# A change to a kernel

A Trainium2 kernel in Tile. Each change is traced through the code before it is run; then its result is given, and at the end why.

## The inputs

From the reference program:

~~~python
D_MODEL = 1024
BATCH = 1
SEQ = 512
DEPTH = 2
CHUNK = 64
N_A_LAYERS = DEPTH // 2
N_B_LAYERS = DEPTH - N_A_LAYERS
HEAD_DIM = 64
N_MIX_HEADS = (3 * D_MODEL // 4) // HEAD_DIM
D_MIX = N_MIX_HEADS * HEAD_DIM
N_MEM_HEADS = 4
D_MEMQ = D_MODEL - D_MIX
N_MEM = 256
LORA_W = 64
LORA_A = 64
LORA_V = 32
LORA_G = 128
LN_X_EPS = 64e-5
RMS_EPS = 1e-6
LEFT_CHUNKS = 8
BAND = (LEFT_CHUNKS + 1) * CHUNK
PAD_LEN = LEFT_CHUNKS * CHUNK
REL_CLIP = 256
REL_TABLE = CHUNK + REL_CLIP
D_FF = 256 * ((8 * D_MODEL // 3 + 255) // 256)
CONV_W = 3
kernel_name = 'hybrid_rwkv7_chunkattn_yoco_mem'
~~~

The reference program's inputs, by name, type and shape:

~~~text
x: float32 [1, 512, 1024]
mem: float32 [1, 256, 1024]
mem_norm: float32 [1024]
ln1: float32 [2, 1024]
ln2: float32 [2, 1024]
w_out: float32 [2, 1024, 1024]
w_mem_kv: float32 [2, 1024, 512]
ffn_in: float32 [2, 1024, 5632]
ffn_conv: float32 [2, 3, 2816]
ffn_conv_b: float32 [2, 2816]
ffn_out: float32 [2, 2816, 1024]
a_w_in: float32 [1, 1024, 2560]
a_mu_rkv: float32 [1, 3, 768]
a_mu_x: float32 [1, 3, 1024]
a_w0: float32 [1, 768]
a_w1: float32 [1, 1024, 64]
a_w2: float32 [1, 64, 768]
a_a0: float32 [1, 768]
a_a1: float32 [1, 1024, 64]
a_a2: float32 [1, 64, 768]
a_g1: float32 [1, 1024, 128]
a_g2: float32 [1, 128, 768]
a_k_k: float32 [1, 768]
a_k_a: float32 [1, 768]
a_r_k: float32 [1, 12, 64]
a_lnx_w: float32 [1, 768]
a_lnx_b: float32 [1, 768]
a_mu_v: float32 [0, 1024]
a_v0: float32 [0, 768]
a_v1: float32 [0, 1024, 32]
a_v2: float32 [0, 32, 768]
ln_kv: float32 [1024]
w_kv: float32 [1024, 1536]
b_w_in: float32 [1, 1024, 1024]
b_rel: float32 [1, 12, 320]
ln_f: float32 [1024]
~~~

## The kernel

This version passes the check below. Parts that the changes do not touch are left out, as marked.

~~~python
import math
from contextlib import ExitStack
import numpy as np
import concourse.bass as bass
import concourse.tile as tile
from concourse import mybir
from concourse._compat import with_exitstack
F32 = mybir.dt.float32
F32R = mybir.dt.float32r
AF = mybir.ActivationFunctionType
ALU = mybir.AluOpType
AX = mybir.AxisListType
I32 = mybir.dt.int32
PSUM = bass.MemoryType.PSUM
P = 128
S = 512
KD = 8
NPAIR = 6
NFF = 22
NMEM = 256
NCH = 8
RMS_EPS = 1e-6
LN_X_EPS = 64e-5
_VEC = [
# ... lines 25 to 29 left out
    ("cw0_0", 22), ("cw1_0", 22), ("cw2_0", 22), ("cb_0", 22),
    ("cw0_1", 22), ("cw1_1", 22), ("cw2_1", 22), ("cb_1", 22),
]
VOFF = {}
_o = 0
for _n, _c in _VEC:
    VOFF[_n] = (_o, _c)
    _o += _c
NVEC = _o
_CST = [("ident", 128), ("ones_d", 2), ("blk1", 128), ("blkc", 128), ("hs1", 2), ("hsm", 2),
        ("m1", 128), ("i64", 64), ("x0", 256)]
NCST0 = 130
COFF = {}
_o = 0
for _n, _c in _CST:
    COFF[_n] = (_o, _c)
    _o += _c
NCST = _o
def _constants():
    f = np.float32
    c = np.zeros((P, NCST), f)
    def put(name, a):
        o, n = COFF[name]
        c[:, o:o + n] = a
    i = np.arange(P)
    same = (i[:, None] // 64) == (i[None, :] // 64)
    put("ident", np.eye(P, dtype=f))
    put("ones_d", np.full((P, 2), 1.0 / 1024, f))
    put("blk1", same.astype(f))
    hs = ((i[:, None] // 64) == np.arange(2)[None, :]).astype(f)
    put("hs1", hs)
    put("hsm", hs / f(64))
    put("blkc", np.eye(P, dtype=f) - same.astype(f) / f(64))
    s = (i % 64)[:, None]
    t = np.arange(64)[None, :]
    put("m1", np.concatenate([(s < t), (s <= t)], axis=1).astype(f))
    put("i64", (s == t).astype(f))
    put("x0", (np.arange(32)[None, None, :] == 4 * np.arange(8)[None, :, None] + (i // 32)[:, None, None])
        .astype(f).reshape(P, 256))
    return c
def weave(gens, tc=None):
    live = [[g[0], float(g[1]), 0.0, 0.0, g[2] if len(g) > 2 else 0, None] for g in gens]
    now = 0.0
    while live:
        free = [e for e in live if e[5] is None or e[5]()]
        ready = [e for e in free if e[3] <= now]
        if not ready:
            now = min(e[3] for e in free)
            continue
        e = min(ready, key=lambda x: (x[1] <= 0, x[2] / (x[1] or 1.0)))
        e[5] = None
        try:
            with tc.high_priority(e[4]) if e[4] else ExitStack():
                y = next(e[0])
        except StopIteration:
            live.remove(e)
            continue
        if callable(y):
            e[5] = y
            continue
        cost, wait = y if isinstance(y, tuple) else (y, 0)
        now += cost
        e[2] += cost
        e[3] = now + wait
@with_exitstack
def trunk_kernel(ctx, tc, A, out):
    nc = tc.nc
    PE, V, SC, GP = nc.tensor, nc.vector, nc.scalar, nc.gpsimd
    cp = ctx.enter_context(tc.tile_pool(name="cp", bufs=1))
    wp = ctx.enter_context(tc.tile_pool(name="wp", bufs=3))
    dp = ctx.enter_context(tc.tile_pool(name="dp", bufs=1, space=bass.MemoryType.DRAM))
    banks = {}
    def open_banks(stack, **n):
        for k, b in n.items():
            banks[k] = stack.enter_context(tc.tile_pool(name="ps" + k, bufs=b, space=PSUM))
    open_banks(ctx, D=2)
    cst = cp.tile([P, NCST0], F32, name="cst")
    cs2 = []
    vec = cp.tile([P, NVEC], F32, name="vec")
    r1h = cp.tile([P, KD, S], F32R, name="r1h")
    r1l = cp.tile([P, KD, S], F32R, name="r1l")
    acc = cp.tile([P, S], F32, name="acc")
    rho = cp.tile([P, S], F32, name="rho")
    rc = cp.tile([P, 4], F32, name="rc")
    def C(name, lo=0, n=None):
        o, w = COFF[name]
        t, o = (cst, o) if o < NCST0 else (cs2[0], o - NCST0)
        return t[:, o + lo:o + lo + (w if n is None else n)]
    def Vc(name, i):
        return vec[:, VOFF[name][0] + i:VOFF[name][0] + i + 1]
    def ps_d(shape=(P, S)):
        return banks["D"].tile(list(shape), F32, name="psd", tag="psd")
    def ps_s(shape=(P, S)):
        return banks["S"].tile(list(shape), F32, name="pss", tag="pss")
    def ps_l(shape=(P, S)):
        return banks["L"].tile(list(shape), F32, name="psl", tag="psl")
    def ps_f(shape=(P, S)):
        return banks["F"].tile(list(shape), F32, name="psf", tag="psf")
    def ups():
        return ps_s((P, 8, 64))
    def open_tmp(stack, n):
        banks["tmp"] = stack.enter_context(tc.tile_pool(name="ep", bufs=n))
    def tmp(dt=F32, shape=(P, S)):
        return banks["tmp"].tile(list(shape), dt, name="tmp", tag="tmp")
    lo_on = [0]
    def split_w(raw, n, src=None):
        hi = wp.tile([P, 1024], F32R, name="whi", tag="whi")
        lo = wp.tile([P, 1024], F32R, name="wlo", tag="wlo")
        SC.copy(hi[:, :n], raw)
        if src is not None:
            SC.activation(lo[:, :n], raw, AF.Copy, scale=-1.0)
            GP.dma_start(lo[:, :n], src, accum_op=ALU.add)
        else:
            V.tensor_tensor(lo[:, :n], raw, hi[:, :n], op=ALU.subtract)
        return hi, lo
    def load_w(src, n=1024):
        raw = wp.tile([P, 1024], F32, name="wraw", tag="wraw", bufs=2)
        nc.sync.dma_start(raw[:, :n], src)
        return split_w(raw[:, :n], n, src if lo_on[0] else None)
    def mm3(ps, wh, wl, ah, al, start, stop):
        PE.matmul(ps, wh, ah, start=start, stop=False)
        PE.matmul(ps, wh, al, start=False, stop=False)
        PE.matmul(ps, wl, ah, start=False, stop=stop)
    K8 = list(range(8))
    def dense(ps, units, act, order=None, start=True, stop=True):
        ks = [(w, j, k) for w, kk in units for j, k in enumerate(kk)]
        if order is not None:
            ks = [next(q for q in ks if q[2] == k) for k in order]
        for n, ((wh, wl), j, k) in enumerate(ks):
            ah, al = act(k)
# ... lines 160 to 167 left out
    def run(g):
        for y in g:
            assert not callable(y) or y()
    def pair_of(h_, l_):
        return lambda k: (h_[:, k], l_[:, k])
    def split_to(h_, l_, src):
        SC.copy(h_, src)
        V.tensor_tensor(l_, src, h_, op=ALU.subtract)
    def rsqrt_small(pool, a, n):
        r = pool.tile([P, 8], F32, name="rsq", tag="rsq")
        q = pool.tile([P, 8], F32, name="rsq2", tag="rsq2")
        V.tensor_scalar(r[:, :n].bitcast(I32), a.bitcast(I32), -0.5, 1597463007.0, op0=ALU.mult, op1=ALU.add)
        for _ in range(3):
            V.tensor_tensor(q[:, :n], r[:, :n], r[:, :n], op=ALU.mult)
            V.scalar_tensor_tensor(q[:, :n], q[:, :n], -0.5, a, op0=ALU.mult, op1=ALU.mult)
            V.scalar_tensor_tensor(r[:, :n], q[:, :n], 1.5, r[:, :n], op0=ALU.add, op1=ALU.mult)
        return r
    def norm_tile(src, m, gain, h_, l_):
        sq = acc if m == 0 else tmp()
        SC.activation(sq[:], src, AF.Square)
        if m:
            V.tensor_tensor(acc[:], acc[:], sq[:], op=ALU.add)
        if gain is not None:
            scaled_split(src, m, gain, h_, l_)
    def scaled_split(src, m, gain, h_, l_):
        SC.activation(h_[:, m], src, AF.Copy, scale=Vc(gain, m))
        V.scalar_tensor_tensor(l_[:, m], src, Vc(gain, m), h_[:, m], op0=ALU.mult, op1=ALU.subtract)
    def norm_rho(acc_, rho_, n=4, rc_=None):
        run(norm_steps(acc_, rho_, n, rc_))
    def norm_steps(acc_, rho_, n=4, rc_=None):
        ps = ps_s()
        for t in range(n):
            PE.matmul(ps[:, 2 * t:2 * t + 2], acc_[:, t * P:(t + 1) * P], C("ones_d"), start=True, stop=True)
        a = cp.tile([P, 8], F32, name="rha", tag="rha")
        V.tensor_scalar(a[:, :n], ps[:, 0:2 * n:2], RMS_EPS, None, op0=ALU.add)
        r = rsqrt_small(cp, a[:, :n], n)
        if rc_ is not None:
            V.tensor_copy(rc_[:, :n], r[:, :n])
        yield 0
        bc = tmp()
        V.tensor_copy(bc[:, :n * P].rearrange("p (t c) -> p t c", c=P), r[:, :n].unsqueeze(2).to_broadcast([P, n, P]))
        pt = ps_s()
        for t in range(n):
            PE.transpose(pt[:, t * P:(t + 1) * P], bc[:, t * P:(t + 1) * P], C("ident"))
        SC.copy(rho_, pt[:, :n * P])
    def mem_attention(l, score, cost, dst, pr_tile, pt_tile):
        prs, pts = {}, {}
        def rows(f, hh):
            st = cp.tile([P, 16], F32, name="mst", tag="mst", bufs=2)
            for q2 in range(2):
                pp_ = prs[f, hh, q2] = pr_tile(hh, q2)
                ps = ps_s()
                for qq in range(2):
                    score(ps[:, qq * 256:(qq + 1) * 256], f, hh, slice((q2 * 2 + qq) * P, (q2 * 2 + qq + 1) * P))
                yield cost
                V.tensor_reduce(st[:, q2 * 2:q2 * 2 + 2], ps[:].rearrange("p (a b) -> p a b", a=2),
                                axis=AX.X, op=ALU.max, negate=True)
                for qq in range(2):
                    qt = q2 * 2 + qq
# ... lines 227 to 233 left out
        def turn(f, hh):
            for kt in range(2):
                ps = ps_s()
                for qt in range(4):
                    o = (qt % 2) * 256 + kt * P
                    PE.transpose(ps[:, qt * P:(qt + 1) * P], prs[f, hh, qt // 2][:, o:o + P], C("ident"))
                yield 430
                t_ = pts[f, hh, kt] = pt_tile(f, hh, kt)
                SC.copy(t_, ps[:])
        def values(f):
            pso = ps_s()
            for kt in range(2):
                for hh in range(2):
                    hs = slice(hh * 64, hh * 64 + 64)
                    PE.matmul(pso[hs, :], vm[l][:, kt, (f * 2 + hh) * 64:(f * 2 + hh + 1) * 64], pts[f, hh, kt],
                              start=kt == 0, stop=kt == 1)
            yield 1720
            dst(f, pso)
# ... lines 252 to 261 left out
    def mem_cost(score):
        return 2 * (2 * (2 * score + 2 * 430) + 1720)
    def out_ahead(l, act, order, n, pre):
        for m in range(n):
            w = load_w(A["w_out"][l, m])
            ps = ps_d()
            pre.append((w, ps))
            yield from dense(ps[:], [(w, K8)], act, order=order, stop=False)
# ... lines 270 to 283 left out
    SEVEN = [j for j in range(4, 18) if j % 3 != 0]
    HT = (slice(0, 256), slice(256, 512))
    def ffn(l, hp, ih, il, h_, l_, xT, after, last=None):
        f3h = hp.tile([P, NFF - 8, S], F32R, name="f3h")
        f3l = hp.tile([P, NFF - 8, S], F32R, name="f3l")
        xd = dp.tile([KD, P, S], F32, name="xd", tag="xd", bufs=2)
        act = pair_of(ih, il)
        def hid(j):
            return (h_[:, j], l_[:, j]) if j < 8 else (f3h[:, j - 8], f3l[:, j - 8])
        def low(k):
            return (f3h, f3l)[k // 2][:, 10 + 2 * (k % 2):12 + 2 * (k % 2)]
        def high(k):
            return xh[0][:, 2 * k:2 * k + 2]
        xh = []
        def B(r, c):
            return lambda k: (ih[:, 4 * r + k, HT[c]], il[:, 4 * r + k, HT[c]])
        def T(n):
            n -= 1
            return lambda k: (high(k)[:, n // 2, HT[n % 2]], low(k)[:, n // 2, HT[n % 2]])
        def sums(k):
            u, w = tmp(), tmp()
            for t_, q in ((u, k), (w, k + 4)):
                nc.sync.dma_start(t_[:], xd[q])
                SC.activation(t_[:], t_[:], AF.Copy, scale=Vc(f"ln2_{l}", q))
            t12, t34 = tmp(), tmp()
            V.tensor_tensor(t12[:, HT[0]], u[:, HT[1]], u[:, HT[0]], op=ALU.subtract)
            V.tensor_tensor(t34[:, HT[0]], w[:, HT[1]], u[:, HT[1]], op=ALU.subtract)
            V.tensor_tensor(t12[:, HT[1]], w[:, HT[1]], t12[:, HT[0]], op=ALU.subtract)
            V.tensor_tensor(t34[:, HT[1]], w[:, HT[0]], t12[:, HT[1]], op=ALU.subtract)
            for n, t_ in enumerate((t12, t34)):
                split_to(high(k)[:, n], low(k)[:, n], t_[:])
        def gated(j, g, v):
            c = tmp()
            SC.activation(c[:], g[:], AF.Identity, scale=Vc(f"cw2_{l}", j), bias=Vc(f"cb_{l}", j))
            V.scalar_tensor_tensor(c[:, 1:S], g[:, 0:S - 1], Vc(f"cw1_{l}", j), c[:, 1:S], op0=ALU.mult, op1=ALU.add)
            V.scalar_tensor_tensor(c[:, 2:S], g[:, 0:S - 2], Vc(f"cw0_{l}", j), c[:, 2:S], op0=ALU.mult, op1=ALU.add)
            SC.activation(c[:], c[:], AF.Gelu)
            V.tensor_tensor(c[:], v, c[:], op=ALU.mult)
            split_to(*hid(j), c[:])
        def eight(j):
# ... lines 324 to 335 left out
            gated(j, g, pv[:])
        def prod(ps, w, o, a, start=True):
            wh, wl = w
            for k in range(4):
                ws = slice(o + k * P, o + k * P + P)
                ah, al = a(k)
                PE.matmul(ps, wh[:, ws], ah, start=start and k == 0, stop=False, skip_group_check=not start)
                PE.matmul(ps, wh[:, ws], al, start=False, stop=False, skip_group_check=not start)
            for k in range(4):
                PE.matmul(ps, wl[:, o + k * P:o + k * P + P], a(k)[0], start=False, stop=k == 3,
                          skip_group_check=not start)
        def own(name, n):
            return tuple(hp.tile([P, n], F32R, name=name + q, tag=name + q) for q in "hl")
        def split2(w, raw):
            split_to(w[0][:], w[1][:], raw)
            return w
        def seven(j):
            rv = wp.tile([P, 1024], F32, name="wraw", tag="wraw", bufs=2)
            rg = hp.tile([P, 1024], F32, name="rg", tag="rg", bufs=2)
# ... lines 355 to 389 left out
        xh.append(mid.tile([P, KD, S], F32R, name="xh", tag="xT"))
        rest = None
        for j in range(NFF):
# ... lines 393 to 405 left out
            if j == SEVEN[-1] + 1:
                xT = mid.tile([P, KD, S], F32, name="xT", tag="xT")
# ... lines 408 to 424 left out
    HS = (top, bot)
    mid = ctx.enter_context(tc.tile_pool(name="mid", bufs=1))
    xT = mid.tile([P, KD, S], F32, name="xT", tag="xT")
# ... lines 428 to 431 left out
    open_banks(actx, S=4, L=2)
    open_tmp(actx, 6)
    lp = actx.enter_context(tc.tile_pool(name="lp", bufs=1))
    cs2.append(lp.tile([P, NCST - NCST0], F32, name="cs2"))
    kmT0 = lp.tile([P, 2, NMEM], F32, name="kmT0")
    vm0 = lp.tile([P, 2, 256], F32, name="vm0")
    vm = {0: vm0}
    kv1 = dp.tile([2, P, 2, 256], F32, name="kv1", tag="kv1")
    gsh = lp.tile([P, S], F32R, name="gsh")
    gsl = lp.tile([P, S], F32R, name="gsl")
    zw = lp.tile([P, S], F32R, name="zw")
    E = lp.tile([P, NCH, 65], F32, name="E")
    Tts = [lp.tile([P, NCH, 64], F32, name=f"Tt{n_}") for n_ in range(3)]
    om = lp.tile([P, 18], F32, name="om")
    blk1 = lp.tile([P, P], F32R, name="blk1")
    zs = lp.tile([P, S], F32R, name="zs")
    kneg = lp.tile([P, 6], F32, name="kneg")
    oka, kah = (lp.tile([P, 6], F32, name=n_) for n_ in ("oka", "kah"))
    aw0h = lp.tile([P, 12], F32, name="aw0h")
    kp = actx.enter_context(tc.tile_pool(name="kp", bufs=1))
    def kt_(name, shape=(P, S), bufs=None, dt=F32):
        if bufs is None:
            return kp.tile(list(shape), dt, name=name, tag=name)
        return kp.tile(list(shape), dt, name=name, tag=name, bufs=bufs)
    def flat(t, n):
        return t[:].rearrange("p a b c -> p (a b c)").rearrange("p (m s) -> p m s", m=n)
    def bc8(ap):
        return ap.unsqueeze(1).to_broadcast([P, 8, 64])
    def lora_load(idx):
        raw = wp.tile([P, 1024], F32, name="wraw", tag="wraw", bufs=2)
        nc.sync.dma_start(raw[:], A["lora"][idx])
        return raw
    nc.sync.dma_start(vec, A["vec"])
    xs = [kt_("Lr", (P, 32, 32))[:].rearrange("p a b -> p (a b)").rearrange("p (m s) -> p m s", m=2),
          kt_("MQ", (P, 8, 128))[:].rearrange("p a b -> p (a b)").rearrange("p (m s) -> p m s", m=2)]
    xs += [flat(kt_("AR", (P, NCH, 2, 64), bufs=2), 2) for _ in range(2)]
    lraw = []
    for q in range(4):
# ... lines 470 to 474 left out
    lraw.append(lora_load(1))
    memT = [flat(kt_("VT", (P, 3, NCH, 64), bufs=2), 6)[:, 0:4] for _ in range(2)]
    for u in range(2):
        nc.sync.dma_start(memT[u], A["memT"][:, 4 * u:4 * u + 4])
# ... lines 479 to 484 left out
    hact = pair_of(r1h, r1l)
    mh, ml = (flat(kt_("ML", (P, 2, NCH, 192), bufs=2), 12)[:, 0:8].bitcast(F32R) for _ in range(2))
    macc = kt_("W", (P, 8, 64))[:].rearrange("p c t -> p (c t)")
    mrc = lp.tile([P, 4], F32, name="mrc")
    def lora_split(idx, raw):
        w = split_w(raw[:], 1024)
        mraw = xT[:, 3 * idx:3 * idx + 2].rearrange("p m s -> p (m s)")
        r3 = raw[:].rearrange("p (k f) -> p k f", k=8)
        m3 = mraw.rearrange("p (k f) -> p k f", k=8)
        for nm, lo, hi_ in ([("mux_w", 0, 64), ("mux_a", 64, 128)] if idx == 0 else [("mux_g", 0, 128)]):
            o, n = VOFF[nm]
            V.tensor_tensor(m3[:, :, lo:hi_], r3[:, :, lo:hi_],
                            vec[:, o:o + 8].unsqueeze(2).to_broadcast([P, 8, hi_ - lo]), op=ALU.mult)
        return w, split_w(mraw, 1024)
    for m in range(KD):
        scaled_split(xs[m // 2][:, m % 2], m, "ln1_0", r1h, r1l)
        if m == 1:
            lw = lora_split(0, lraw[0])
    for m in range(KD):
        sq = acc if m == 0 else tmp()
        SC.activation(sq[:], xs[m // 2][:, m % 2], AF.Square)
        if m:
            V.tensor_tensor(acc[:], acc[:], sq[:], op=ALU.add)
    norm_rho(acc, rho[:])
    GP.memset(acc[:], 1.0)
    GP.memset(acc[:, 0:S:64], 0.0)
    V.tensor_copy(blk1[:], C("blk1"))
    o_ = VOFF["mu_r"][0]
    V.tensor_scalar(om[:], vec[:, o_:o_ + 18], -1.0, 1.0, op0=ALU.mult, op1=ALU.add)
    o_ = VOFF["k_k"][0]
    V.tensor_scalar(kneg[:], vec[:, o_:o_ + 6], -1.0, None, op0=ALU.mult)
    o_ = VOFF["k_a"][0]
    V.tensor_scalar(oka[:], vec[:, o_:o_ + 6], -0.5, 1.0, op0=ALU.mult, op1=ALU.add)
    V.tensor_scalar(kah[:], vec[:, o_:o_ + 6], 0.5, None, op0=ALU.mult)
    o_ = VOFF["a0"][0]
    V.tensor_scalar(aw0h[:], vec[:, o_:o_ + 12], 0.5, None, op0=ALU.mult)
    def lora_pair(idx, w, wm):
# ... lines 522 to 527 left out
        V.tensor_tensor(z[:], pa[:], rho[:], op=ALU.mult)
        V.tensor_tensor(z[:], z[:], b_[:], op=ALU.subtract)
        V.tensor_tensor(z[:, 1:S], z[:, 1:S], b_[:, 0:S - 1], op=ALU.add)
        if idx == 0:
            SC.activation(z[0:64, :], z[0:64, :], AF.Tanh)
            SC.copy(zw[0:64, :], z[0:64, :])
            SC.copy(zs[64:128, :], z[64:128, :])
            V.tensor_tensor(zw[64:128, :], z[0:64, :], zw[0:64, :], op=ALU.subtract)
            V.tensor_tensor(zs[0:64, :], z[64:128, :], zs[64:128, :], op=ALU.subtract)
        else:
            SC.activation(z[:], z[:], AF.Tanh, scale=0.5)
            V.tensor_scalar(z[:], z[:], 0.5, 0.5, op0=ALU.mult, op1=ALU.add)
            split_to(gsh[:], gsl[:], z[:])
    def mem_kv():
        norm = norm_steps(macc[:, :NMEM], macc[:, NMEM:], 2, mrc)
        yield next(norm)
        for l in range(2):
            km, vm_ = (kmT0, vm0) if l == 0 else (tmp(F32, (P, 2, 256)) for _ in range(2))
            for f in range(2):
                w = load_w(A["w_memk"][l, f])
# ... lines 548 to 552 left out
            for u in range(2):
                wh, wl = load_w(A["w_memv"][l, u])
                for j in range(4):
                    k = u * 4 + j
                    for t in range(2):
                        ws = slice(j * 256, (j + 1) * 256)
                        ts = slice(t * P, (t + 1) * P)
                        pt = ps[t][:, :256]
                        PE.matmul(pt, mh[:, k, ts], wh[:, ws], start=k == 0, stop=False)
                        PE.matmul(pt, ml[:, k, ts], wh[:, ws], start=False, stop=False)
                        PE.matmul(pt, mh[:, k, ts], wl[:, ws], start=False, stop=k == 7)
                    yield 650
            for t in range(2):
                SC.activation(vm_[:, t], ps[t][:, :256], AF.Copy, scale=mrc[:, t:t + 1])
            if l:
                nc.sync.dma_start(kv1[0], km)
                nc.sync.dma_start(kv1[1], vm_)
    MEMKV_COST = 2 * (16 * 648 + 8 * 650) + 600
    def c3(ap):
        return ap.rearrange("p (c t) -> p c t", c=NCH)
    I64 = COFF["i64"][0] - NCST0
    def head_rsqrt(sq, sel, fix, bank):
        ps = bank()
        for t in range(4):
            PE.matmul(ps[:, 2 * t:2 * t + 2], sq[:, t * P:(t + 1) * P], C(sel), start=True, stop=True)
        a = kt_("hra", (P, 8), bufs=2)
        fix(a[:], ps[:, 0:8])
        r = rsqrt_small(kp, a[:], 8)
        yield 700, 3000
        bc = tmp()
        V.tensor_copy(bc[:].rearrange("p (g c) -> p g c", c=64), r[:].unsqueeze(2).to_broadcast([P, 8, 64]))
        pt = bank()
        for t in range(4):
            PE.transpose(pt[:, t * P:(t + 1) * P], bc[:, t * P:(t + 1) * P], C("ident"))
        yield pt
    U = [(c, h, HS[h], HS[1 - h]) for c in range(NCH) for h in range(2)]
    MC = 16 * 80
    def prepare(i, T):
        if i > 1:
            lo_on[0] = 1
        T["w"] = load_w(A["wA"][i * 3 + 1])
        wa = kt_("wa", (P, 2, P))
        for h in range(2):
            nc.sync.dma_start(wa[HS[h]], A["wa2"][i].rearrange("p (a f) -> p a f", a=2))
        wah = kt_("wah", (P, 2, P), dt=F32R)
        wal = kt_("wal", (P, 2, P), dt=F32R)
        split_to(wah[:], wal[:], wa[:])
        pz = ps_s()
        pa = ps_s()
        PE.matmul(pz[:], wah[:, 0], zw[:], start=True, stop=False)
        PE.matmul(pa[:], wah[:, 1], zs[:], start=True, stop=False)
        PE.matmul(pz[:], wal[:, 0], zw[:], start=False, stop=True)
        PE.matmul(pa[:], wal[:, 1], zs[:], start=False, stop=True)
        yield 860
        sig = tmp()
# ... lines 608 to 611 left out
        def proj(j, nm, nxt):
            w = T.pop("w")
            if nm == "r":
                lo_on[0] = int(i > 0)
            if nxt is not None:
                T["w"] = load_w(A["wA"][i * 3 + nxt])
            ps = ps_d()
            yield from dense(ps[:], [(w, K8)], hact)
            p_ = tmp()
            V.tensor_tensor(p_[:], ps[:], rho[:], op=ALU.mult)
            d = vs[i % 2] if nm == "v" else kt_("krv", bufs=2)[:]
            SC.activation(d, p_[:], AF.Copy, scale=om[:, j * 6 + i:j * 6 + i + 1])
            V.scalar_tensor_tensor(d[:, 1:S], p_[:, 0:S - 1], Vc("mu_" + nm, i), d[:, 1:S], op0=ALU.mult, op1=ALU.add)
            T[nm] = d
        dE = kt_("dE", (P, NCH), bufs=3)
        Ei = kt_("Ei")
        KB = KBs[i % 2]
        AR = kt_("AR", (P, NCH, 2, 64), bufs=2)
        Tt = Tts[i % 3]
        bon = kt_("bon", bufs=3)
        kn = kt_("kn")
        kh = kt_("kh")
        def decay():
            cum = tmp()
            V.tensor_tensor_scan(cum[:], acc[:], sig[:], 0.0, op0=ALU.mult, op1=ALU.add)
            SC.activation(E[:, :, 1:65], c3(cum[:]), AF.Exp, scale=-math.exp(-0.5))
            SC.copy(dE[:], E[:, :, 64])
            SC.activation(Ei[:], cum[:], AF.Exp, scale=math.exp(-0.5))
            yield 0
        def keys():
            k = T["k"]
            SC.activation(kn[:], k, AF.Copy, scale=kneg[:, i:i + 1])
            sq = tmp()
            SC.activation(sq[:], kn[:], AF.Square)
            hr = head_rsqrt(sq, "hs1", lambda o, p: V.tensor_scalar(o, p, 1e-24, None, op0=ALU.max), ps_s)
            yield next(hr)
            pr_ = next(hr)
            V.tensor_tensor(kn[:], kn[:], pr_[:], op=ALU.mult)
            V.tensor_tensor(AR[:, :, 0, :], c3(kn[:]), E[:, :, 0:64], op=ALU.mult)
            b = tmp()
            V.scalar_tensor_tensor(b[:], th[:], 1.0, kn[:], op0=ALU.add, op1=ALU.mult)
            V.scalar_tensor_tensor(KB[:, :, 1, :], c3(b[:]), -0.5, c3(Ei[:]), op0=ALU.mult, op1=ALU.mult)
            f = tmp()
            SC.activation(f[:], th[:], AF.Identity, scale=kah[:, i:i + 1], bias=oka[:, i:i + 1])
            V.tensor_tensor(kh[:], k, f[:], op=ALU.mult)
            V.tensor_tensor(KB[:, :, 0, :], c3(kh[:]), c3(Ei[:]), op=ALU.mult)
            yield 430
            psl = ups()
            for c, h, ap, vp in U:
                PE.matmul(psl[ap, c], AR[ap, c, 0], KB[ap, c, 1], start=True, stop=True)
            Lc = kt_("Lc", (P, NCH, 32))
            d1 = dp.tile([4, NCH, 32, 32], F32, name="d1", tag="d1", bufs=2)
            for u in range(4):
                rw = slice(u * 32, u * 32 + 32)
                SC.copy(Lc[rw], psl[rw, :, u % 2 * 32:u % 2 * 32 + 32])
                nc.sync.dma_start(d1[u].rearrange("c i s -> i c s"), Lc[rw])
            SC.copy(KB[:, :, 2, :], KB[:, :, 0, :])
            Lr = kt_("Lr", (P, 32, 32))
            for g in range(4):
                nc.sync.dma_start(Lr[g * 32:g * 32 + 32], d1[:].rearrange("u c i s -> (u c) i s"))
            X = kt_("Xs", (P, 8, 32))
            V.tensor_copy(X[:].rearrange("p m i -> p (m i)"), C("x0"))
            for q in range(31):
                k, n = q // 4 + 1, 31 - q
                L1 = Lr[:, q + 1:, q:q + 1]
                if k <= 2:
                    for m in range(k):
                        V.scalar_tensor_tensor(X[:, m, q + 1:], L1[:, :, 0], X[:, m, q:q + 1], X[:, m, q + 1:],
                                               op0=ALU.mult, op1=ALU.add)
                    continue
                u = kt_("Xu", (P, 80))
                uv = u[:, 0:k * n].rearrange("p (m i) -> p m i", i=n)
                V.tensor_tensor(uv, L1.rearrange("p i o -> p o i").to_broadcast([P, k, n]),
                                X[:, 0:k, q:q + 1].to_broadcast([P, k, n]), op=ALU.mult)
                V.tensor_tensor(X[:, 0:k, q + 1:], X[:, 0:k, q + 1:], uv, op=ALU.add)
            d2 = dp.tile([4, NCH, 8, 4, 32], F32, name="d2", tag="d2", bufs=2)
            for g in range(4):
                nc.sync.dma_start(d2[:, :, :, g, :].rearrange("u c m i -> (u c) m i"), X[g * 32:g * 32 + 32])
            for u in range(4):
                rw = slice(u * 32, u * 32 + 32)
                nc.sync.dma_start(Tt[rw, :, u % 2 * 32:u % 2 * 32 + 32], d2[u].rearrange("c m g i -> (m g) c i"))
            yield MC
        def bonus():
# ... lines 695 to 698 left out
            rkh, rkl = tmp(F32R), tmp(F32R)
            split_to(rkh[:], rkl[:], rk[:])
            yield 0
            pb = ps_s()
            PE.matmul(pb[:], blk1[:], rkh[:], start=True, stop=False)
            PE.matmul(pb[:], blk1[:], rkl[:], start=False, stop=True)
            T["pb"] = pb
            yield 430
        kk, bo = keys(), bonus()
        at = {1: decay(), 7: kk, 8: kk, 10: kk, 12: bo}
        for n, y in enumerate(chain(proj(1, "k", 0), proj(0, "r", 2), proj(2, "v", None))):
            yield y
            if n + 1 in at:
                y = next(at[n + 1])
                if y:
                    yield y
        yield 0, 1500
        yield next(bo)
        V.tensor_tensor(bon[:], T["pb"][:], T["v"], op=ALU.mult)
        T.update(KB=KB, AR=AR, dE=dE, bon=bon, Tt=Tt)
    PREP_COST = 24 * 648 + 860 + 700 + 430 + MC + 430
    def front(i, T):
        v, KB, AR, Tt = c3(T["v"]), T["KB"], T["AR"], T["Tt"]
        ML = kt_("ML", (P, 2, NCH, 192), bufs=2)
        for c4 in range(2):
            ps = [ps_s((P, 4, 128)) for _ in range(2)]
            for c in range(4):
                cc = c4 * 4 + c
                for h in range(2):
                    PE.matmul(ps[h][:, c], KB[HS[h], cc, 1 - h:3 - h].rearrange("p s t -> p (s t)"),
                              AR[HS[h], cc].rearrange("p s t -> p (s t)"), start=True, stop=True)
            for h in range(2):
                V.tensor_tensor(ML[:, h, c4 * 4:c4 * 4 + 4, 0:128], ps[h][:],
                                C("m1").unsqueeze(1).to_broadcast([P, 4, 128]), op=ALU.mult)
            yield 1000
        Rq = kt_("Rq", (P, 8, 64), bufs=2)
        SC.copy(Rq[:], AR[:, :, 1, :])
        VT = kt_("VT", (P, 3, NCH, 64), bufs=2)
        def rows_kb():
            ps = [ups(), ups()]
            for c in range(8):
                for h in range(2):
                    PE.transpose(ps[h][:, c], KB[HS[h], c, 1 - h:3 - h].rearrange("p s t -> p (s t)"),
                                 cs2[0][HS[h], I64:I64 + 64])
            for h in range(2):
                SC.copy(ML[:, h, :, 128:192], ps[h][:])
        def rows_av():
            ps = [ups(), ups()]
            for c in range(8):
                for h in range(2):
                    PE.matmul(ps[h][HS[h], c], AR[HS[h], c, 0], cs2[0][HS[h], I64:I64 + 64], start=True, stop=True)
                for h in range(2):
                    PE.matmul(ps[h][HS[1 - h], c], v[HS[h], c], C("blkc", h * 64, 64)[HS[h]], start=True, stop=True)
            for h in range(2):
                SC.copy(VT[:, h], ps[h][:])
# ... lines 754 to 758 left out
    FRONT_COST = 2 * 1000 + 1000 + 800
    def own_tiles():
        return (kt_("W", (P, 8, 64)), kt_("MQ", (P, 8, 128)), kt_("X", (P, 8, 32)), kt_("Tl", (P, NCH, 32)),
                kt_("g2h", (P, P), dt=F32R), kt_("g2l", (P, P), dt=F32R), ps_l)
    def other_tiles():
        ar = kt_("AR", (P, NCH, 2, 64), bufs=2)[:].rearrange("p c s t -> p (c s t)")
        part = lambda o, n: ar[:, o:o + 8 * n].rearrange("p (c t) -> p c t", c=8)
        mq = kt_("Lr", (P, 32, 32))[:].rearrange("p a b -> p (a b)").rearrange("p (c t) -> p c t", c=8)
        g = kt_("Xs", (P, 2, P), dt=F32R)
        return part(0, 64), mq, part(512, 32), part(768, 32), g[:, 0], g[:, 1], ps_d
    def back(i, T, dst, tiles=own_tiles, go=None):
        Rq, dE, bon, ML, VT, Tt = (T[n] for n in ("Rq", "dE", "bon", "ML", "VT", "Tt"))
        W, MQ, X5, Tl, g2h, g2l, bank = tiles()
        g2 = tmp(F32, (P, P)) if go is not None else kt_("g2", (P, P))
        nc.sync.dma_start(g2, A["g2"][i])
        split_to(g2h[:], g2l[:], g2[:])
        for lo in (slice(0, 32), slice(64, 96)):
            V.transpose(Tl[lo], Tt[lo, :, 0:32])
        ps = ups()
        for c, h, ap, vp in U:
            lo, hi_ = slice(h * 64, h * 64 + 32), slice(h * 64 + 32, h * 64 + 64)
            PE.matmul(ps[hi_, c, 0:32], ML[lo, h, c, 32:64], Tl[lo, c], start=True, stop=True,
                      tile_position=(h * 64, h * 64 + 32))
        for h in range(2):
            hi_ = slice(h * 64 + 32, h * 64 + 64)
            SC.copy(X5[hi_], ps[hi_, :, 0:32])
        yield 650
        ps = ups()
        for c, h, ap, vp in U:
            PE.matmul(ps[ap, c], ML[vp, h, c, 0:64], VT[vp, h, c], start=True, stop=True)
        SC.copy(VT[:, 2], ps[:])
        yield MC
        ps = ups()
        for c, h, ap, vp in U:
            lo, hi_ = slice(h * 64, h * 64 + 32), slice(h * 64 + 32, h * 64 + 64)
            PE.matmul(ps[lo, c, 0:32], X5[hi_, c], Tt[hi_, c, 32:64], start=True, stop=True,
                      tile_position=(h * 64 + 32, h * 64))
        for h in range(2):
            lo = slice(h * 64, h * 64 + 32)
            SC.copy(Tt[lo, :, 32:64], ps[lo, :, 0:32])
        yield 650, 400
        for c4 in (slice(0, 4), slice(4, 8)):
            ps = ps_s((P, 4, 2, 64))
            for c in range(c4.start, c4.stop):
                for h in range(2):
                    PE.matmul(ps[HS[h], c % 4], Tt[HS[h], c], VT[HS[h], h:3:2 - h, c], start=True, stop=True)
            SC.copy(W[:, c4], ps[:, :, 0])
            for h in range(2):
                SC.copy(VT[HS[h], h, c4], ps[HS[h], :, 1])
            yield 1100
        G, St = VT[:, 2], W
        yield 0, 300
        for c4 in (slice(0, 4), slice(4, 8)):
            ps = ps_s((P, 4, 128))
            for c in range(c4.start, c4.stop):
                for h in range(2):
                    PE.matmul(ps[HS[h], c % 4], W[HS[h], c], ML[HS[h], h, c, 64:192], start=True, stop=True)
            V.tensor_tensor(MQ[:, c4, 64:128], ps[:, :, 64:128], C("i64").unsqueeze(1).to_broadcast([P, 4, 64]), op=ALU.add)
            V.tensor_tensor(MQ[:, c4, 0:64], ps[:, :, 0:64], Rq[:, c4], op=ALU.add)
            yield 1100
        psg = ups()
        for c, h, ap, vp in U:
            PE.matmul(psg[ap, c], ML[:, h, c, 128:192], VT[:, h, c], start=True, stop=True)
        V.tensor_tensor(G, psg[:], dE[:].unsqueeze(2).to_broadcast([P, NCH, 64]), op=ALU.mult)
        SC.copy(St[:, 1], G[:, 0])
        yield MC
        psc = bank((P, 8, 64))
        psy = bank((P, 8, 64))
        for c in range(8):
            for h in range(2):
                PE.matmul(psy[HS[h], c], VT[:, h, c], ML[:, h, c, 64:128], start=c == 0, stop=False)
        yield 1700
        for c in range(8):
            if 0 < c < 7:
                for h in range(2):
                    PE.matmul(psc[HS[h], c], MQ[HS[h], c, 64:128], St[HS[h], c], start=True, stop=True)
                V.scalar_tensor_tensor(St[:, c + 1], psc[:, c], dE[:, c:c + 1], G[:, c], op0=ALU.mult, op1=ALU.add)
                yield 150
            if c:
                for h in range(2):
                    PE.matmul(psy[HS[h], c], St[HS[h], c], MQ[HS[h], c, 0:64], start=False, stop=c == 7)
                yield 150, (600 if c < 7 else 0)
        yc = tmp()
        SC.copy(yc[:], psy[:].rearrange("p c t -> p (c t)"))
        T["state"] = True
        sq = tmp()
        SC.activation(sq[:], yc[:], AF.Square)
        yield 0, 1700
        hr = head_rsqrt(sq, "hsm", lambda o, p: V.tensor_scalar(o, p, LN_X_EPS, None, op0=ALU.add), ps_s)
        yield next(hr)
        pr_ = next(hr)
        if go is not None:
            yield go
        pg = ps_s() if i == NPAIR - 1 else ps_l()
        mm3(pg[:], g2h[:], g2l[:], gsh[:], gsl[:], True, True)
        V.tensor_tensor(yc[:], yc[:], pr_[:], op=ALU.mult)
        V.scalar_tensor_tensor(yc[:], yc[:], Vc("lnx_w", i), bon[:], op0=ALU.mult, op1=ALU.add)
        dst(i, yc, pg)
        yield 1080
    BACK_COST = 2 * 650 + 2 * MC + 4 * 1100 + 1700 + 6 * 150 + 7 * 150 + 700 + 1080
    mixd = dp.tile([4, P, S], F32, name="mixd", tag="mixd")
    def dst_mix(i, yc, pg):
        V.scalar_tensor_tensor(yc[:], yc[:], Vc("lnx_b", i), pg[:], op0=ALU.add, op1=ALU.mult)
        if i < 4:
            nc.sync.dma_start(mixd[i], yc[:])
        else:
            split_to(r1h[:, i], r1l[:, i], yc[:])
    def q_mem(src, act, qm):
        for f in range(2):
            w = load_w(src(f))
            ps = ps_d()
            yield from dense(ps[:], [(w, K8)], act)
            V.scalar_tensor_tensor(qm[f], ps[:], 0.125, rho[:], op0=ALU.mult, op1=ALU.mult)
    def dst_mem(f, pso):
        SC.copy(r1h[:, 6 + f], pso[:])
        V.tensor_tensor(r1l[:, 6 + f], pso[:], r1h[:, 6 + f], op=ALU.subtract)
    def flush_mix():
        for m in range(4):
            t_ = tmp()
            nc.sync.dma_start(t_[:], mixd[m])
            split_to(r1h[:, m], r1l[:, m], t_[:])
            yield 1
    def chain(*gs_):
        for g in gs_:
            yield from g
    def lora_one():
        yield from lora_pair(1, *lora_split(1, lraw[1]))
# ... lines 886 to 888 left out
    for _ in range(3):
        next(first)
    for m in range(KD):
        sq = macc[:, :NMEM] if m == 0 else tmp()[:, :NMEM]
        SC.activation(sq, memT[m // 4][:, m % 4], AF.Square)
        if m:
            V.tensor_tensor(macc[:, :NMEM], macc[:, :NMEM], sq, op=ALU.add)
    for m in range(KD):
        src = memT[m // 4][:, m % 4]
        SC.activation(mh[:, m], src, AF.Copy, scale=Vc("mem_norm", m))
        V.scalar_tensor_tensor(ml[:, m], src, Vc("mem_norm", m), mh[:, m], op0=ALU.mult, op1=ALU.subtract)
    weave([(first, .981 * PREP_COST), (chain(lora_one(), mem_kv()), 16 * 648 + MEMKV_COST)])
    act1 = hact
# ... lines 902 to 910 left out
    def score_a(ps, f, hh, qc):
        PE.matmul(ps, qmA[f][HS[hh], qc], kmT0[HS[hh], f], start=True, stop=True)
# ... lines 913 to 915 left out
    def told(g, n):
        yield from g
        over.add(n)
    AHEAD = [0, 1, 2, 3, 6, 7, 4]
    NA = 4
# ... lines 921 to 938 left out
    def later(ns):
        yield 0, ns
# ... lines 941 to 952 left out
    mid2 = ctx.enter_context(tc.tile_pool(name="mid2", bufs=1))
    r2h = mid2.tile([P, KD, S], F32R, name="r2h")
    r2l = mid2.tile([P, KD, S], F32R, name="r2l")
    act2 = pair_of(r2h, r2l)
    fctx = ExitStack()
    open_banks(fctx, S=2, F=4)
# ... lines 959 to 961 left out
    with fctx:
        hp = fctx.enter_context(tc.tile_pool(name="hpA", bufs=1))
        xT = ffn(0, hp, r2h, r2l, r1h, r1l, xT, lambda xT, m: norm_tile(xT[:, m], m, "ln1_1", r2h, r2l))
        norm_rho(acc, rho[:], 4, rc)
    with ExitStack() as bctx:
        open_banks(bctx, S=6)
        open_tmp(bctx, 4)
        bp = bctx.enter_context(tc.tile_pool(name="bp", bufs=1))
        ap_ = bctx.enter_context(tc.tile_pool(name="ap", bufs=2))
        mixb = dp.tile([KD, P, S], F32, name="mixb", tag="mixb")
        kmT1, vm1 = (bp.tile([P, 2, 256], F32, name=n_) for n_ in ("kmT1", "vm1"))
# ... lines 973 to 975 left out
        def put_aside(m, src):
            t_ = tmp()
            SC.copy(t_[:], src)
            nc.sync.dma_start(mixb[m], t_[:])
        def take_back(*ms):
            for m in ms:
                yield lambda: (m if m < 4 else f"m{m - 6}") in done
                t_ = tmp()
                nc.sync.dma_start(t_[:], mixb[m])
                split_to(r2h[:, m], r2l[:, m], t_[:])
                yield 1
# ... lines 987 to 989 left out
        LAG = 3
        UNITS = [0, 1, "m0", "m1", 2, 3, 4, 5]
        def after_unit(i, n):
            at = UNITS.index(i) - n
            return lambda: at < 0 or UNITS[at] in done
        def q_proj(i, T, unit=None):
            yield after_unit(i if unit is None else unit, 3)
            w = load_w(A["wB"][i])
            ps = ps_d()
            yield from dense(ps[:], [(w, K8)], act2)
            q = tmp()
            V.scalar_tensor_tensor(q[:], ps[:], 0.125, rho[:], op0=ALU.mult, op1=ALU.mult)
            qs = ap_.tile([P, 2, S], F32R, name="qs", tag="qs", bufs=3)
            for h in range(2):
                SC.copy(qs[HS[h], h], q[HS[h]])
                V.tensor_tensor(qs[HS[1 - h], h], q[HS[h]], qs[HS[h], h], op=ALU.subtract)
            T["q"] = qs
        def k_proj(i, T):
# ... lines 1008 to 1013 left out
            ks = ap_.tile([P, 2, S], F32R, name="ks", tag="ks")
            kl = ap_.tile([P, 2, S], F32R, name="kl", tag="kl")
# ... lines 1016 to 1022 left out
        def v_proj(g):
            yield lambda: g < 2 or 2 * g - 3 in done
            vS[g] = ap_.tile([P, 4, 256], F32, name="vS", tag="vS")
# ... lines 1026 to 1039 left out
        def attention(i, T):
            yield lambda: "k" in T and i // 2 in vS
            qs, (ks, kl) = T["q"], T["k"]
            big = [ap_.tile([P, S], F32, name="big", tag="big", bufs=3) for hh in range(2)]
# ... lines 1044 to 1046 left out
            pts = [ap_.tile([P, 4, S], F32, name="ptT", tag="ptT", bufs=3) for hh in range(2)]
            sbs = {}
            def rows(hh, qt):
                n = (qt + 1) * P
                st = ap_.tile([P, 4], F32, name="st", tag="st", bufs=6)
# ... lines 1052 to 1056 left out
                sb = sbs[hh, qt] = ap_.tile([P, S], F32, name="sb", tag="sb", bufs=4)
# ... lines 1058 to 1062 left out
            def turn(hh, qt):
                n = (qt + 1) * P
                pst_ = ps_s()
                for kt in range(qt + 1):
                    PE.transpose(pst_[:, kt * P:(kt + 1) * P], sbs[hh, qt][:, kt * P:(kt + 1) * P], C("ident"))
                yield n * 0.85
                SC.copy(pts[hh][:, 0:qt + 1, qt * P:(qt + 1) * P], pst_[:, :n].rearrange("p (a b) -> p a b", b=P))
# ... lines 1070 to 1088 left out
        ATT_COST = 2 * 1280 * 1.7 + 2300
# ... lines 1090 to 1093 left out
        def pt_tile(f, hh, kt):
            if f not in ptB:
                ptB[f] = ap_.tile([P, 4, S], F32, name="ptT", tag="ptT", bufs=3)
            return ptB[f][:, hh * 2 + kt]
        Tm = [{}, {}]
        def mem_qk(f):
            yield from q_proj(6 + f, Tm[f], f"m{f}")
            yield after_unit(f"m{f}", 2)
            ks = ap_.tile([P, 2, S], F32R, name="ks", tag="ks")
            kl = ap_.tile([P, 2, S], F32R, name="kl", tag="kl")
            for h in range(2):
                SC.copy(ks[HS[h], h, :NMEM], kmT1[HS[h], f])
                SC.copy(ks[HS[1 - h], h, :NMEM], kmT1[HS[h], f])
                for rows_ in HS:
                    V.tensor_tensor(kl[rows_, h, :NMEM], kmT1[HS[h], f], ks[HS[h], h, :NMEM], op=ALU.subtract)
            Tm[f]["k"] = ks, kl
        def score_b(ps, f, hh, qc):
            ks, kl = Tm[f]["k"]
            PE.matmul(ps, Tm[f]["q"][:, hh, qc], ks[:, hh, :NMEM], start=True, stop=False)
            PE.matmul(ps, Tm[f]["q"][:, hh, qc], kl[:, hh, :NMEM], start=False, stop=True)
        def dst_memb(f, pso):
            put_aside(6 + f, pso[:])
            done.add(f"m{f}")
        def wait_for(c):
            yield c
        memB = mem_attention(1, score_b, 430, dst_memb,
                             lambda hh, q2: ap_.tile([P, S], F32, name="sb", tag="sb", bufs=4), pt_tile)
        pre = []
        att = [attention(i, Tb[i]) for i in range(NPAIR)]
        weave([(chain(*att[:2], wait_for(lambda: "k" in Tm[1]), memB, *att[2:]), NPAIR * ATT_COST + mem_cost(430)),
               (chain(*qk(1), mem_qk(0), mem_qk(1), v_proj(1), *qk(2), *qk(3), v_proj(2), q_proj(4, Tb[4]),
                      q_proj(5, Tb[5]), k_proj(4, Tb[4]), take_back(0, 1, 2, 6, 7), k_proj(5, Tb[5]), take_back(3),
                      out_ahead(1, act2, [0, 1, 2, 6, 7, 3], 2, pre)),
                1.05 * (6 * 16 * 648 + 2 * 32 * 324 + 12 * 648))])
    with ExitStack() as fctx:
        open_banks(fctx, S=2, F=4)
        open_tmp(fctx, 6)
        hp = fctx.enter_context(tc.tile_pool(name="hpB", bufs=1))
        out_proj(1, act2, "ln2_1", r1h, r1l, xT, [0, 1, 2, 6, 7, 3, 4, 5], pre, [0, 1, 2, 6, 7, 3])
        norm_rho(acc, rho[:])
        def after(xT, m):
            norm_tile(xT[:, m], m, None, None, None)
            SC.activation(xT[:, m], xT[:, m], AF.Copy, scale=Vc("ln_f", m))
        def finish(us, hid, xT):
            m = KD - 1
            hts = (slice(0, 256), slice(256, 512))
            def half(u):
                ps = pss[u] = ps_d((P, 256))
                yield from dense(ps[:], us, lambda k: tuple(t[:, hts[u]] for t in hid(k)))
            def store(u):
# ... lines 1144 to 1155 left out
                for g in range(0, KD, 4):
                    o = wp.tile([P, 1024], F32, name="wraw", tag="wraw", bufs=2)
# ... lines 1158 to 1166 left out
def _wtile(w, nf=P):
    nk = w.shape[0] // P
    nm = w.shape[1] // nf
    return np.ascontiguousarray(w.reshape(nk, P, nm, nf).transpose(2, 1, 0, 3).reshape(nm, P, nk * nf))
def _vtile(w):
    n = w.shape[1] // 256
    return np.ascontiguousarray(w.reshape(2, 4, P, n, 256).transpose(3, 0, 2, 1, 4).reshape(n, 2, P, 1024))
def _cols(v):
    return v.reshape(-1, P).T
def layout(i):
    g = {k: np.asarray(v) for k, v in i.items()}
    A = {}
# ... lines 1179 to 1193 left out
    wa = _wtile(g["a_w_in"][0])
# ... lines 1195 to 1216 left out
def kernel(**inputs):
# ... lines 1218 to 1221 left out
    A = layout(inputs)
    nc = _bacc.Bacc("TRN2", target_bir_lowering=False, num_devices=1)
    arrays, aps = {}, {}
    for name, a in A.items():
        arrays[f"in_{name}_dram"] = a
        aps[name] = nc.dram_tensor(f"in_{name}_dram", a.shape, _mybir.dt.from_np(a.dtype), kind="ExternalInput").ap()
    out = nc.dram_tensor("out_0_dram", (P, KD, S), F32, kind="ExternalOutput").ap()
# ... lines 1229 to 1234 left out
~~~

## The check

Each version is built for the chip and then run in the instruction-level simulator with its race detector on. The run must end, and the outputs must be finite and agree with the reference within bounds. A version can fail by a data race, a semaphore race, a deadlock, NaN or inf, wrong values, a read of memory that it has not written, or a refusal by the build. The simulator fills memory that was never written with NaN and refuses most reads of bytes that still belong to an earlier tile. Tile gives a tile its slot at its first write; tiles of one tag take their slots in the order in which the code first writes them, while other ready work may be reordered; a deadlock over slots is found when the kernel is built.

## Change 1, to the kernel above

~~~diff
--- before.py
+++ after.py
@@ -36,7 +36,7 @@
     VOFF[_n] = (_o, _c)
     _o += _c
 NVEC = _o
-_CST = [("ident", 128), ("ones_d", 2), ("blk1", 128), ("blkc", 128), ("hs1", 2), ("hsm", 2),
+_CST = [("ident", 128), ("ones_d", 2), ("blk1", 128), ("blkc", 128), ("hsel", 48), ("hput", 256),
         ("m1", 128), ("i64", 64), ("x0", 256)]
 NCST0 = 130
 COFF = {}
@@ -56,9 +56,10 @@
     put("ident", np.eye(P, dtype=f))
     put("ones_d", np.full((P, 2), 1.0 / 1024, f))
     put("blk1", same.astype(f))
-    hs = ((i[:, None] // 64) == np.arange(2)[None, :]).astype(f)
-    put("hs1", hs)
-    put("hsm", hs / f(64))
+    j = np.arange(48)[None, :]
+    put("hsel", ((j >= 16) & (j < 32) & ((j // 8) % 2 == i[:, None] // 64)).astype(f))
+    j = np.arange(256)[None, :]
+    put("hput", (i[:, None] % 32 == 16 * (j // 128) + 8 * (j % 128 // 64)).astype(f))
     put("blkc", np.eye(P, dtype=f) - same.astype(f) / f(64))
     s = (i % 64)[:, None]
     t = np.arange(64)[None, :]
@@ -174,8 +175,8 @@
         SC.copy(h_, src)
         V.tensor_tensor(l_, src, h_, op=ALU.subtract)
     def rsqrt_small(pool, a, n):
-        r = pool.tile([P, 8], F32, name="rsq", tag="rsq")
-        q = pool.tile([P, 8], F32, name="rsq2", tag="rsq2")
+        r = pool.tile([P, 8 if n <= 8 else n], F32, name="rsq", tag="rsq")
+        q = pool.tile([P, 8 if n <= 8 else n], F32, name="rsq2", tag="rsq2")
         V.tensor_scalar(r[:, :n].bitcast(I32), a.bitcast(I32), -0.5, 1597463007.0, op0=ALU.mult, op1=ALU.add)
         for _ in range(3):
             V.tensor_tensor(q[:, :n], r[:, :n], r[:, :n], op=ALU.mult)
@@ -571,20 +572,29 @@
     def c3(ap):
         return ap.rearrange("p (c t) -> p c t", c=NCH)
     I64 = COFF["i64"][0] - NCST0
-    def head_rsqrt(sq, sel, fix, bank):
-        ps = bank()
-        for t in range(4):
-            PE.matmul(ps[:, 2 * t:2 * t + 2], sq[:, t * P:(t + 1) * P], C(sel), start=True, stop=True)
-        a = kt_("hra", (P, 8), bufs=2)
-        fix(a[:], ps[:, 0:8])
-        r = rsqrt_small(kp, a[:], 8)
-        yield 700, 3000
-        bc = tmp()
-        V.tensor_copy(bc[:].rearrange("p (g c) -> p g c", c=64), r[:].unsqueeze(2).to_broadcast([P, 8, 64]))
-        pt = bank()
-        for t in range(4):
-            PE.transpose(pt[:, t * P:(t + 1) * P], bc[:, t * P:(t + 1) * P], C("ident"))
+    def head_rsqrt(sq, fix):
+        ps = ps_s((P, 64))
+        for u in range(2):
+            for g in range(4):
+                gs = slice(32 * g, 32 * g + 32)
+                t = g * P + u * 64
+                PE.matmul(ps[gs], C("hsel", 16 - 16 * u, 32), sq[:, t:t + 64], start=u == 0, stop=u == 1,
+                          tile_position=(0, 32 * g))
+        a = kt_("hra", (P, 64), bufs=2)
+        fix(a[:], ps[:])
+        r = rsqrt_small(kp, a[:], 64)
+        yield 400, 3000
+        pt = [ps_s((P, 2, P)) for _ in range(2)]
+        for u in range(2):
+            for g in range(4):
+                gs = slice(32 * g, 32 * g + 32)
+                PE.matmul(pt[g % 2][:, g // 2, u * 64:u * 64 + 64], C("hput", 128 * u, 128)[gs], r[gs, :64],
+                          start=True, stop=True, tile_position=(32 * g, 0))
         yield pt
+    def times_heads(x, pt):
+        x4 = x.rearrange("p (a b c) -> p a b c", a=2, b=2)
+        for b in range(2):
+            V.tensor_tensor(x4[:, :, b], x4[:, :, b], pt[b][:], op=ALU.mult)
     U = [(c, h, HS[h], HS[1 - h]) for c in range(NCH) for h in range(2)]
     MC = 16 * 80
     def prepare(i, T):
@@ -643,10 +653,9 @@
             SC.activation(kn[:], k, AF.Copy, scale=kneg[:, i:i + 1])
             sq = tmp()
             SC.activation(sq[:], kn[:], AF.Square)
-            hr = head_rsqrt(sq, "hs1", lambda o, p: V.tensor_scalar(o, p, 1e-24, None, op0=ALU.max), ps_s)
+            hr = head_rsqrt(sq, lambda o, p: V.tensor_scalar(o, p, 1e-24, None, op0=ALU.max))
             yield next(hr)
-            pr_ = next(hr)
-            V.tensor_tensor(kn[:], kn[:], pr_[:], op=ALU.mult)
+            times_heads(kn[:], next(hr))
             V.tensor_tensor(AR[:, :, 0, :], c3(kn[:]), E[:, :, 0:64], op=ALU.mult)
             b = tmp()
             V.scalar_tensor_tensor(b[:], th[:], 1.0, kn[:], op0=ALU.add, op1=ALU.mult)
@@ -659,7 +668,7 @@
             psl = ups()
             for c, h, ap, vp in U:
                 PE.matmul(psl[ap, c], AR[ap, c, 0], KB[ap, c, 1], start=True, stop=True)
-            Lc = kt_("Lc", (P, NCH, 32))
+            Lc = kt_("Xs", (P, 8, 32))
             d1 = dp.tile([4, NCH, 32, 32], F32, name="d1", tag="d1", bufs=2)
             for u in range(4):
                 rw = slice(u * 32, u * 32 + 32)
@@ -844,14 +853,14 @@
         sq = tmp()
         SC.activation(sq[:], yc[:], AF.Square)
         yield 0, 1700
-        hr = head_rsqrt(sq, "hsm", lambda o, p: V.tensor_scalar(o, p, LN_X_EPS, None, op0=ALU.add), ps_s)
+        hr = head_rsqrt(sq, lambda o, p: V.tensor_scalar(o, p, 1.0 / 64, LN_X_EPS, op0=ALU.mult, op1=ALU.add))
         yield next(hr)
         pr_ = next(hr)
         if go is not None:
             yield go
         pg = ps_s() if i == NPAIR - 1 else ps_l()
         mm3(pg[:], g2h[:], g2l[:], gsh[:], gsl[:], True, True)
-        V.tensor_tensor(yc[:], yc[:], pr_[:], op=ALU.mult)
+        times_heads(yc[:], pr_)
         V.scalar_tensor_tensor(yc[:], yc[:], Vc("lnx_w", i), bon[:], op0=ALU.mult, op1=ALU.add)
         dst(i, yc, pg)
         yield 1080
~~~

### Trace

1. Hunks in order.
- `_CST`: `hs1`, `hsm` (2 columns each) give way to `hsel` (48) and `hput` (256); `cs2` grows by 300 columns; `m1`, `i64`, `x0` offsets move.
- `_constants`: fills `hsel`, `hput`.
- `rsqrt_small`: tags `rsq`, `rsq2` widen to n = 64 in `kp`.
- `head_rsqrt`: new matmuls into `ps_s((P, 64))` and two `ps_s((P, 2, P))`, pool S, tag `pss`; `hra` becomes (P, 64); new `times_heads`.
- `keys`: new call, `times_heads(kn[:], ...)`.
- `Lc` moves to tag `Xs`, one slot.
- `back`: scale 1/64 moves into `fix`; `pr_` is two tiles; `times_heads(yc[:], pr_)`.

2. Constants. `NCST0 = 130` still covers `ident` and `ones_d`; `I64` comes from `COFF`. `hsel[p, j]` is 1 for j in 16..23 when p < 64, and for j in 24..31 when p >= 64. For u=0, `C("hsel", 16, 32)` takes j 16..47: output rows 0..7 sum head 0, rows 8..15 head 1, rows 16..31 get zero. For u=1, j 0..31: rows 0..15 get zero, rows 16..23 head 0, rows 24..31 head 1. The largest column is 47 of 48.

3. First matmul loop. Trip u=0, g=0: `ps[0:32]`, `sq[:, 0:64]`, start. Trip u=0, g=3: `ps[96:128]`, `sq[:, 384:448]`, start. Last trip u=1, g=3: `sq[:, 448:512]`, accumulate, stop. Four groups are open in one bank: do the starts clear each other? The Trainium skill, "PSUM — Partial Sum Buffer", states that a first matmul clears bits only in the quadrants it writes, and that different column tiles may share a bank. Each g owns quadrant g, and `tile_position=(0, 32 * g)` equals the output's start partition. All 128 partitions and 64 columns are written before `fix(a[:], ps[:])`. Row 32g+16u+8h+x then holds head h's sum for token 128g+64u+c, so no row is an empty zero fed to the root.

4. Second loop. `hput[p, j]` is 1 where p%32 = 16·(j//128) + 8·(j%128//64). The slice for u gives output partition m the row 32g+16u+8·(m//64), which is head m//64, token 128g+64u+c. It lands in `pt[g % 2][:, g // 2, u*64:...]`. In `times_heads`, token = 256a+128b+c, so g = 2a+b and `pt[b][:, a]` matches: g=3 gives b=1, a=1, tokens 384..511. Shapes are [P,2,128] on both sides with one PSUM input. The scale `1.0 / 64` replaces `hsm`. Both operands start at partition 32g, matching `tile_position=(32 * g, 0)`; the builder's handling of row 96 is not printed, and the skill lists 0/32/64/96 as positions.

5. Do two row tiles share a bank? Issue order is u=0: g0→`pt[0]`, g1→`pt[1]`, g2→`pt[0]`, g3→`pt[1]`; then again for u=1. Each matmul has K=32 and M=128, so it is a row tile writing all four quadrants. `pt[0]` is 256 fp32, 1 KiB, within one bank, and receives row tiles 0 and 64; `pt[1]` receives row tiles 32 and 96. The same PSUM page quotes that different row tiles cannot access one bank at the same time, that software must synchronise them, and that such writes raised a collision. The Trainium skill, "TensorE: Matmul & The Clock Gate", gives four K=32 row tiles running concurrently, about 4 ns apart in start. So g0 and g2 overlap, the single matmul g1 between them being yet another row tile. In-order start and end does not remove the overlap. The outputs are disjoint columns (0..63 and 128..191 at u=0), so no data dependence puts a wait between them, and Tile gives two TensorE instructions queue order only. No printed line separates them.

6. Comparison with the passing code, to test step 5. `rows_kb`, `rows_av` and `front` give each row tile h its own `ps[h]`. Each `U` loop that uses two row tiles puts them in one tile but on different quadrants. The new loop is the only printed case of two row tiles in the same bank and quadrants. It is met at the first `head_rsqrt`, in `keys` of pair 0, on every schedule. The start flags are harmless for values, since nothing accumulates in `pt`.

7. `Lc` on tag `Xs`, one slot. Order of first writes: `Lc` by `SC.copy(Lc[rw], ...)`, then `X` by `V.tensor_copy(..., C("x0"))`. `X` waits for the four `dma_start(d1[u]..., Lc[rw])` reads, which depend on `psl`. `Lc` of the next pair waits for the `d2` stores of `X`, which depend on earlier work. All four `rw` slices are written before they are read. `other_tiles` also takes `Xs` for `g`, held until `mm3` after `yield go`; a later `Lc` or `X` would wait on it, as `X` already does. The lines that order these calls are left out.

8. PSUM slots, S=4. In `keys`: `ps` is released after `fix`; the yield falls before `pt`, and both `pt` tiles are written and read in one resumption, two slots. In `back`: `pt` twice, plus `pg = ps_s()` for i=5, three slots in one step. With `go`, two slots rather than one are held across `yield go`, leaving two for the other thread, which needs three at its peak if it is `back(5)` with its own `pt` pair and `pg`. There `mm3` precedes `times_heads(yc[:], pr_)` in code, but `pg` has no data link to it, so VectorE can free `pt` first and `pg` then takes a slot. Which call passes `go` is left out; a deadlock is not shown by printed lines.

9. `rsq` in `kp`, one slot: `r` is held across `yield 400, 3000` and read by four plus four matmuls, where a copy read it before. A second `head_rsqrt` in that window waits for TensorE reads issued later; the release point is the same resumption as before, though now on the TensorE queue. This is only a possible slot cycle: tiles of tag `rsq` take the slot in the order in which the code first writes them, and otherwise the scheduler allocates by readiness. `norm_steps` uses `cp` with n ≤ 4, unchanged.

10. Space per partition: `cs2` +1200 B, `hra` +448 B, `rsq` and `rsq2` +448 B, `Lc` −1024 B; net +1072 B. The total cannot be formed from printed lines.

11. Weighing. Indices and values close in steps 2 to 4. The shared bank of step 5 is present on every schedule and no line closes it; slot deadlock and space are only possible, though they would be met at build. The alternation g%2 keeps adjacent matmuls apart, which may satisfy a check of neighbours only, so a pass keeps real weight. The forecast is a PSUM bank conflict between row tiles 0 and 64 in `pt[0]`.

Verdict before the run: it fails with a data race (chance of passing: 36 in 100).

### Result

The version failed with a data race.

~~~text
PsumBankConflict: PSUM bank conflict (core 0): PE WRITE(pss_559) and the earlier PE WRITE(pss_559) both use PSUM bank 3, partitions 0-31, and nothing orders them: the earlier instruction is PE instruction #225 and engine PE is only synchronized with PE instructions through #202. PSUM collision: two Tensor Engine matmuls from different row tiles (stationary operands at SBUF partitions 0 and 64, tiling mode 32x128) write the same PSUM bank quadrant (partitions 0-127 and 0-127) without ordering. The PE array runs different row tiles of one tiling mode concurrently; on trn2 this is NRT error 1004 (PSUM_COLLISION) at 4 or more fp32 columns per matmul and silently wrong sums at 1-2 columns.
Prior Instruction I-561 :  PE Matmult wait:S[DVE_49]>=103 out=[dt.float32@pss_559_set:[[256, 128], [1, 64]]] in=[dt.float32@rsq_529_set:[[64, 32], [1, 64]], dt.float32@cs2_89_set+304:[[1008, 32], [1, 128]]] start_tensor_calc=True stop_tensor_calc=True tile_size=(32, 128) tile_position=(0, 0) 
Current Instruction I-563 :  PE Matmult out=[dt.float32@pss_559_set+128:[[256, 128], [1, 64]]] in=[dt.float32@rsq_529_set+4096:[[64, 32], [1, 64]], dt.float32@cs2_89_set+64816:[[1008, 32], [1, 128]]] start_tensor_calc=True stop_tensor_calc=True tile_size=(32, 128) tile_position=(64, 0) 
~~~

## Trying a fix

Step 5 found it: `pss_559` in bank 3 is `pt[0]`; I-561 (g=0, `tile_position=(0, 0)`) and I-563 (g=2, `(64, 0)`, output +128) are its row tiles 0 and 64, and PE is only synchronized with PE instructions through #202. `pt[1]` has the same slip with 32 and 96. Each row tile needs its own bank.

~~~diff
--- before.py
+++ after.py
@@ -573,5 +573,5 @@
         return ap.rearrange("p (c t) -> p c t", c=NCH)
     I64 = COFF["i64"][0] - NCST0
-    def head_rsqrt(sq, fix):
+    def head_rsqrt(sq, x, fix):
         ps = ps_s((P, 64))
         for u in range(2):
@@ -585,15 +585,12 @@
         r = rsqrt_small(kp, a[:], 64)
         yield 400, 3000
-        pt = [ps_s((P, 2, P)) for _ in range(2)]
-        for u in range(2):
-            for g in range(4):
-                gs = slice(32 * g, 32 * g + 32)
-                PE.matmul(pt[g % 2][:, g // 2, u * 64:u * 64 + 64], C("hput", 128 * u, 128)[gs], r[gs, :64],
+        for g in range(4):
+            gs = slice(32 * g, 32 * g + 32)
+            xs_ = slice(g * P, (g + 1) * P)
+            pt = ps_s((P, P))
+            for u in range(2):
+                PE.matmul(pt[:, u * 64:u * 64 + 64], C("hput", 128 * u, 128)[gs], r[gs, :64],
                           start=True, stop=True, tile_position=(32 * g, 0))
-        yield pt
-    def times_heads(x, pt):
-        x4 = x.rearrange("p (a b c) -> p a b c", a=2, b=2)
-        for b in range(2):
-            V.tensor_tensor(x4[:, :, b], x4[:, :, b], pt[b][:], op=ALU.mult)
+            V.tensor_tensor(x[:, xs_], x[:, xs_], pt[:], op=ALU.mult)
     U = [(c, h, HS[h], HS[1 - h]) for c in range(NCH) for h in range(2)]
     MC = 16 * 80
@@ -654,7 +651,5 @@
             sq = tmp()
             SC.activation(sq[:], kn[:], AF.Square)
-            hr = head_rsqrt(sq, lambda o, p: V.tensor_scalar(o, p, 1e-24, None, op0=ALU.max))
-            yield next(hr)
-            times_heads(kn[:], next(hr))
+            yield from head_rsqrt(sq, kn, lambda o, p: V.tensor_scalar(o, p, 1e-24, None, op0=ALU.max))
             V.tensor_tensor(AR[:, :, 0, :], c3(kn[:]), E[:, :, 0:64], op=ALU.mult)
             b = tmp()
@@ -854,12 +849,9 @@
         SC.activation(sq[:], yc[:], AF.Square)
         yield 0, 1700
-        hr = head_rsqrt(sq, lambda o, p: V.tensor_scalar(o, p, 1.0 / 64, LN_X_EPS, op0=ALU.mult, op1=ALU.add))
-        yield next(hr)
-        pr_ = next(hr)
+        yield from head_rsqrt(sq, yc, lambda o, p: V.tensor_scalar(o, p, 1.0 / 64, LN_X_EPS, op0=ALU.mult, op1=ALU.add))
         if go is not None:
             yield go
         pg = ps_s() if i == NPAIR - 1 else ps_l()
         mm3(pg[:], g2h[:], g2l[:], gsh[:], gsl[:], True, True)
-        times_heads(yc[:], pr_)
         V.scalar_tensor_tensor(yc[:], yc[:], Vc("lnx_w", i), bon[:], op0=ALU.mult, op1=ALU.add)
         dst(i, yc, pg)
~~~

Each g now writes its own PSUM tile, and live tiles never share a bank; a reused slot waits for the VectorE product that read it. Each product directly follows its two matmuls, so one free slot suffices and none is held across `yield go`. SBUF use is unchanged, and the failing version was already built. New risks are four turns over the S slots in place of two, and a later fault that the stop at pair 0 hid. Chance of passing: 83 in 100.

The patched version passed the check.

The run confirms that a PSUM tile per row tile removes the conflict, and that values agree to the end; the patched version was not run on a chip. It cures the fault and keeps the selector scheme. "Each row tile needs its own bank" is too strict: a wait would also do. Given up are the two wide products, now four, and in `back` their place after `yield go`; that move was not tested alone. The "stop at pair 0" is likely, but no message names the caller.

## Why change 1 failed

The rule comes from the Trainium skill, "PSUM — Partial Sum Buffer": different row tiles must not write one bank and quadrant at once, and software must order them. That page reports error 1004 at four or more fp32 columns; these matmuls write 64, so by that page a chip would raise the error too (not run). Before the change, the transposes in `head_rsqrt` read all 128 rows, so each bank had one row tile.

The trace in hindsight. The forecast was right, and step 5 decided it. Step 6's "only printed case" is too wide, though it does not change the verdict. It holds only within one tiling mode: `psy[HS[1], c]` in `back` takes a row tile of all 128 rows and one that starts at row 64, in different modes. Its placing in `keys` of pair 0 is likely, but the message does not name the caller. Steps 7 and 8 rested on left-out lines, and step 9's "allocates by readiness" was a guess. The version built, which settles the doubts on space, slot deadlock and row 96. The result also settles step 11's doubt: the check caught a pair with another matmul between them. The patched version ran to the end, which bears out the selectors of steps 2 to 4 and the shared `Xs` slot of step 7; the four-part view in `times_heads` was not run to the end.

To carry over. When a change adds matmuls with K below 128 at different start partitions, list for each PSUM tile the row tiles that write it and on which quadrants. Disjoint columns or another matmul in between do not order two row tiles in one bank and quadrant.
